# A change to a kernel

A Trainium2 kernel in raw Bass. Each change is traced through the code before it is run; then its result is given, and at the end why.

## The inputs

From the reference program:

~~~python
D_MODEL = 2048
BATCH = 1
SEQ = 256
DEPTH = 1
CHUNK = 64
HEAD_DIM = 64
SWA_HEADS = (D_MODEL // 2) // HEAD_DIM
SWA_KV_HEADS = 2
SWA_GROUP = SWA_HEADS // SWA_KV_HEADS
WINDOW = 128
WINDOW_CHUNKS = WINDOW // CHUNK
BAND = WINDOW_CHUNKS * CHUNK
SB_HEADS = (D_MODEL // 2) // HEAD_DIM
SB_BLOCK = 128
NUM_BUCKETS = 32
MAX_DISTANCE = 128
W_QA = SWA_HEADS * HEAD_DIM
W_KVA = SWA_KV_HEADS * HEAD_DIM
W_SB = SB_HEADS * HEAD_DIM
MIX_WIDTH = W_QA + W_SB
IN_WIDTH = W_QA + 2 * W_KVA + 3 * W_SB
SPLITS = (W_QA, W_QA + W_KVA, W_QA + 2 * W_KVA, W_QA + 2 * W_KVA + W_SB, W_QA + 2 * W_KVA + 2 * W_SB)
D_FF = -(-8 * D_MODEL // (3 * 256)) * 256
N_MOD = 6
EPS = 1e-6
kernel_name = "hybrid_swa_sink_stickbreak_adaln_block"
_drawn_inputs = setup_inputs
def setup_inputs(seed: int = 0) -> dict:
    key = jax.random.key(seed)
    ks = jax.random.split(key, 20)
    f32 = jnp.float32
    nrm = lambda k, shape, s: jax.random.normal(k, shape, f32) * s
    return {
        "x": nrm(ks[0], (BATCH, SEQ, D_MODEL), 1.0),
        "c": nrm(ks[1], (BATCH, D_MODEL), 1.0),
        "w_ada": nrm(ks[2], (DEPTH, D_MODEL, N_MOD * D_MODEL), 0.5 * D_MODEL ** -0.5),
        "b_ada": nrm(ks[3], (DEPTH, N_MOD * D_MODEL), 0.01),
        "g_mix": 1.0 + nrm(ks[4], (DEPTH, D_MODEL), 0.02),
        "w_in": nrm(ks[5], (DEPTH, D_MODEL, IN_WIDTH), D_MODEL ** -0.5),
        "b_in": nrm(ks[6], (DEPTH, IN_WIDTH), 0.02),
        "rel_bias": nrm(ks[7], (NUM_BUCKETS, SWA_HEADS), 0.5),
        "sinks": nrm(ks[8], (DEPTH, SWA_HEADS), 1.0),
        "g_out_a": 1.0 + nrm(ks[9], (DEPTH, W_QA), 0.02),
        "g_out_b": 1.0 + nrm(ks[10], (DEPTH, W_SB), 0.02),
        "w_o": nrm(ks[11], (DEPTH, MIX_WIDTH, D_MODEL), MIX_WIDTH ** -0.5),
        "b_o": nrm(ks[12], (DEPTH, D_MODEL), 0.02),
        "g_ffn": 1.0 + nrm(ks[13], (DEPTH, D_MODEL), 0.02),
        "w_gate": nrm(ks[14], (DEPTH, D_MODEL, D_FF), D_MODEL ** -0.5),
        "w_up": nrm(ks[15], (DEPTH, D_MODEL, D_FF), D_MODEL ** -0.5),
        "w_down": nrm(ks[16], (DEPTH, D_FF, D_MODEL), D_FF ** -0.5),
        "g_final": 1.0 + nrm(ks[17], (D_MODEL,), 0.02),
    }
def setup_inputs(seed=0):
    import zlib
    import numpy as np
    out = dict(_drawn_inputs(seed))
    spreads = {}
    factors = {'b_ada': 3.798,
     'g_mix': 8.0,
     'b_in': 3.714,
     'sinks': 8.0,
     'g_out_a': 8.0,
     'g_out_b': 8.0,
     'b_o': 8.0,
     'g_ffn': 8.0,
     'g_final': 2.838}
    for name, (base, spread) in spreads.items():
        noise = np.random.default_rng([zlib.crc32(name.encode()), seed]).standard_normal(out[name].shape)
        drawn = base * np.exp(spread * noise) if base else spread * noise
        out[name] = __import__('jax').numpy.asarray(drawn.astype(out[name].dtype))
    for name, factor in factors.items():
        out[name] = (out[name] * factor).astype(out[name].dtype)
    return out
~~~

## The kernel

This version passes the check below. Parts that the changes do not touch are left out, as marked.

~~~python
from contextlib import ExitStack
import math
import numpy as np
import concourse.bass as bass
from concourse import mybir
F32 = mybir.dt.float32
F32R = mybir.dt.float32r
BF16 = mybir.dt.bfloat16
ALU = mybir.AluOpType
ACT = mybir.ActivationFunctionType
P = 128
D = 2048
TOK = 256
NBLK = TOK // P
KC = D // P
FF = 5632
FC = FF // P
HEADS = 16
DH = 64
EPS = 1e-6
VECS = 89
SCALE = DH ** -0.5
# ... lines 23 to 26 left out
QA, KA, VA, QS, KS, VS = 0, 1024, 1152, 1280, 2304, 3328
N = 512
HALF = 1024
# ... lines 30 to 39 stand in the diff
F_SLOTS = 16
DOWN_BASE = MAIN + F_ITERS * F_SLOTS
DOWN_SLOTS = FC // 2
ADA_RING1 = 8
# ... lines 44 to 78 stand in the diff
            return stack.enter_context(nc.sbuf_tensor(name, shape, dt))
        def sem(name):
            return ctx.enter_context(nc.semaphore(name))
        resid = sb("resid", [P, NBLK, D])
        with ExitStack() as s:
            table_rows = sb("table_rows", [P, HEADS, 2 * P], F32, s)
        with ExitStack() as s:
            gfin = sb("gfin", [P, D], F32, s)
# ... lines 87 to 91 left out
        act_hi = sb("act_hi", [P, KC, TOK], F32R)
        act_lo = sb("act_lo", [P, KC, TOK], F32R)
# ... lines 94 to 96 left out
        acc = sb("acc", [P, 2, HALF])
        ada = sb("ada", [P, ADA_RING, HALF])
        stage = sb("stage", [P, 2, N])
        ident = sb("ident", [P, P])
        ones = sb("ones", [P, P])
        cols = sb("cols", [P, P])
        mods = sb("mods", [P, 6, KC])
        c_act = sb("c_act", [P, KC])
        scale1 = sb("scale1", [P, KC])
        scale2 = sb("scale2", [P, KC])
        qbias = sb("qbias", [P, 16])
        ssq = sb("ssq", [P, 5, NBLK, 4])
        stat = sb("stat", [P, 30])
        with ExitStack() as a:
            with ExitStack() as s:
                ada1 = sb("ada1", [P, ADA_RING1, HALF], F32, s)
# ... lines 113 to 121 left out
                bo = sb("bo", [P, D], F32, s)
            oA = sb("oA", [P, NBLK, HEADS, DH], F32, a)
            with ExitStack() as s:
                oB = sb("oB", [P, NBLK, HEADS, DH], F32, s)
            qA = sb("qA", [P, 8, TOK], F32, a)
            prob = sb("prob", [P, Z, 3 * P], F32, a)
            probT = sb("probT", [P, Z, 3 * P], F32, a)
# ... lines 129 to 132 left out
            bias = sb("bias", [P, HEADS, 2 * P], F32, a)
            with ExitStack() as s:
                yT = sb("yT", [P, KC, TOK], F32, s)
# ... lines 136 to 139 left out
            gate1 = sb("gate1", [P, D], F32, a)
            bvS = sb("bvS", [P, HALF], F32, a)
            bvA = sb("bvA", [P, P], F32, a)
            gated = sb("gated", [P, N], F32, a)
# ... lines 144 to 147 left out
            sink = sb("sink", [P, HEADS], F32, a)
# ... lines 149 to 159 left out
        gemm = ctx.enter_context(nc.psum_tensor("gemm", [P, 4, N], F32))
        zb = ctx.enter_context(nc.psum_tensor("zb", [P, Z, N], F32))
        tb = ctx.enter_context(nc.psum_tensor("tb", [P, N], F32))
# ... lines 163 to 165 left out
        vb_in = sem("vb_in")
        raw_in = [sem(f"raw_in{i}") for i in range(RING)]
        ada1_in = [sem(f"ada1_in{i}") for i in range(ADA_RING1)]
        ada_in = [sem(f"ada_in{i}") for i in range(ADA_RING)]
        hi_made = sem("hi_made")
        lo_made = sem("lo_made")
        slot_used = sem("slot_used")
        act_evicted = sem("act_evicted")
        dve_evicted = sem("dve_evicted")
        acc_clear = sem("acc_clear")
        acc_seed = sem("acc_seed")
        ada_used = sem("ada_used")
        tb_full = sem("tb_full")
        tb_empty = sem("tb_empty")
        zb_full = sem("zb_full")
        zb_empty = sem("zb_empty")
# ... lines 182 to 185 left out
        ssq_made = sem("ssq_made")
        mean_made = sem("mean_made")
        lns_made = sem("lns_made")
        inv_made = sem("inv_made")
        diag_made = sem("diag_made")
# ... lines 191 to 193 left out
        scale_made = sem("scale_made")
        part_full = sem("part_full")
        part_hi = sem("part_hi")
        part_lo = sem("part_lo")
# ... lines 198 to 206 left out
        valued = sem("valued")
        kept = sem("kept")
# ... lines 209 to 215 stand in the diff
        up_free = sem("up_free")
        hid_high = sem("hid_high")
        stage_free = sem("stage_free")
        gate2_made = sem("gate2_made")
# ... lines 220 to 225 stand in the diff
        stored = sem("stored")
        N_IN = len(GROUPS_IN)
        V_IN = [g for g, s in enumerate(GROUPS_IN) if s[2] == "N"]
        A_IN = [g for g, s in enumerate(GROUPS_IN) if s[2] == "T"]
        PAIRS_X, PAIRS_O = KC // 2, 4
        PART_A, PART_B, PART_2 = PAIRS_X, PAIRS_X + PAIRS_O, PAIRS_X + 2 * PAIRS_O
        ACT_MAIN = len(A_IN) + 1
        DVE_MAIN = len(V_IN) + 1 + 8
# ... lines 234 to 241 left out
        def banks(g):
            return 2 * (g % 2)
        block = ctx.enter_context(nc.Block())
        @block.sync
        def _(sp):
            sp.dma_start(ident[:], ident_c).then_inc(vecs_in, 16)
            rows = lambda v: v.rearrange("l (r p) -> (l r) p", p=P)
            row = 0
# ... lines 250 to 254 left out
            def load_first(k, q, kc):
                sp.dma_start(ada1[:, k % ADA_RING1, :], w_ada[:, kc, bass.ds(q * HALF, HALF)]
                             ).then_inc(ada1_in[k % ADA_RING1], 16)
            for k in range(ADA_RING1):
                load_first(k, 0, k)
            for dst, src in ((tri[:], tri_c), (causal, causal_c), (flip[:], flip_c), (band[:], band_c),
                             (onehot[:], onehot_c), (rel_sb[:], rel_bias)):
# ... lines 262 to 277 stand in the diff
                    sp.wait_ge(lo_made, t - RING + 1)
                r = t % RING
                if g == 0:
                    src = w_in[:, 4 * s:4 * s + 4, KA:KA + 2 * P]
                    dst = raw[:, r, :].rearrange("p (k n) -> p k n", k=4)
                elif g < N_IN:
                    col = GROUPS_IN[g][1]
                    src = w_in[:, 2 * s:2 * s + 2, col:col + N]
                    dst = raw[:, r, :].rearrange("p (k n) -> p k n", k=2)
                else:
                    half, n = divmod(g - N_IN, 4)
                    src = w_o[:, 8 * half + 2 * s:8 * half + 2 * s + 2, n * N:(n + 1) * N]
                    dst = raw[:, r, :].rearrange("p (k n) -> p k n", k=2)
                sp.dma_start(dst, src).then_inc(raw_in[r], 16)
            def load_ada(k):
                q, kc = 4 + k // KC, k % KC
                if k >= ADA_RING:
# ... lines 295 to 316 stand in the diff
                        w, s = (w_gate, k) if k < 8 else (w_up, k - 8)
                        sp.wait_ge(lo_made, i * F_SLOTS + (MAIN + first * F_SLOTS + k - RING + 1))
                        sp.dma_start(raw[:, k % RING, :].rearrange("p (k n) -> p k n", k=2),
                                     w[:, 2 * s:2 * s + 2, bass.ds(i * N + first * N, N)]
                                     ).then_inc(raw_in[k % RING], 16)
# ... lines 322 to 337 left out
            for h in range(2):
                for b, made in enumerate((fin_made, fin1_made)):
                    sp.wait_ge(made, h + 1)
                    sp.dma_start(out_d[:, b, h * HALF:(h + 1) * HALF], fin[:, b, h * HALF:(h + 1) * HALF]).then_inc(stored, 16)
            sp.wait_ge(stored, 16 * 2 * NBLK)
        @block.gpsimd
        def _(pool):
# ... lines 345 to 350 stand in the diff
                    pool.wait_ge(tb_full, fills_until(*{4: ("gate1", 1), 5: ("gate1", 3)}.get(q - 2, ("col", q - 2))))
                nc.gpsimd.memset(acc[:, q % 2, :], 0.0).then_inc(acc_clear, 1)
                pool.wait_ge(acc_clear, q + 1)
# ... lines 354 to 360 stand in the diff
            pe.wait_ge(vecs_in, 16 * 10)
            tr(tb[:, 0:VECS], vecs[0:VECS, :], ident[0:VECS, 0:VECS]).then_inc(tb_full, 1)
            pe.wait_ge(const_in, 16 * 6)
            mm(zb[0:HEADS, 0, 0:REL + 1], rel_sb[:], onehot[:], start=True, stop=True).then_inc(zb_full, 1)
            for j in range(PAIRS_X):
# ... lines 366 to 370 left out
                for cc in range(2):
                    for b in range(NBLK):
                        last = mm(zb[:, (1 + j) % Z, cc * TOK + b * P:cc * TOK + (b + 1) * P],
# ... lines 374 to 378 left out
            for j in range(HEADS // 2):
# ... lines 380 to 382 left out
                mm(zb[:, bank, :], ident_bf[:], band_bf[:].unsqueeze(1).broadcast_to([P, 2, 2 * P]),
                   start=False, stop=True).then_inc(zb_full, 1)
            def sum_cols(q):
                for n in range(8):
                    last = mm(tb[:, n:n + 1], acc[:, q % 2, n * P:(n + 1) * P], ones[:, 0:1],
# ... lines 388 to 397 stand in the diff
                        o = gemm[:, banks(g) + b, 0:width] if width == N else gemm[:, banks(g) + 1, b * width:(b + 1) * width]
                        a_hi, a_lo = hi[:, kc, b * P:(b + 1) * P], lo[:, kc, b * P:(b + 1) * P]
                        h = w_hi[:, r, wbase + j * wstep:wbase + j * wstep + width]
                        l = w_lo[:, r, wbase + j * wstep:wbase + j * wstep + width]
                        st = first and j == 0 and (width == N or b == 0)
# ... lines 403 to 406 left out
            def columns_out(g, r, kcs, first, last_kc, hi, lo, ntiles=4, wstep=N):
                for j, kc in enumerate(kcs):
                    for n in range(ntiles):
# ... lines 410 to 415 left out
                        end = mm(o, l, hi[:, kc, :], start=False, stop=(last_kc and j == len(kcs) - 1), skip_group_check=True)
                return end
            def slot(t):
                g, s, n = group_at(t)
                if s == 0:
# ... lines 421 to 426 stand in the diff
                r = t % RING
                if g == 0:
                    kcs = range(4 * s, 4 * s + 4)
                    columns_out(g, r, kcs, s == 0, s == n - 1, act_hi, act_lo, 1, 2 * P)
                    end = tokens_out(g, r, kcs, s == 0, s == n - 1, act_hi, act_lo, P, wbase=P, wstep=2 * P)
                elif g < N_IN:
                    f = columns_out if GROUPS_IN[g][2] == "T" else tokens_out
                    end = f(g, r, range(2 * s, 2 * s + 2), s == 0, s == n - 1, act_hi, act_lo)
                else:
                    hi, lo = (oTa_hi, oTa_lo) if g < N_IN + 4 else (oTb_hi, oTb_lo)
                    end = tokens_out(g, r, range(2 * s, 2 * s + 2), s == 0, s == n - 1, hi, lo)
                end.then_inc(slot_used, 1)
# ... lines 439 to 467 left out
            def step2(n):
# ... lines 469 to 475 left out
                else:
# ... lines 477 to 479 left out
                    mm(z[:, TOK:3 * P], tri[:], pr[:, TOK:3 * P], start=False, stop=True,
                       skip_group_check=True).then_inc(second, 1)
# ... lines 482 to 499 left out
            def t_job(i, kind, j):
                pe.wait_ge(tb_empty, T0 + i)
                if kind == "gate1":
                    q = 4 + j // 2
                    pe.wait_ge(ada_used, (q + 1) * KC)
                    last = mm(tb[:], ones[:], acc[:, q % 2, (j % 2) * N:(j % 2 + 1) * N], start=True, stop=True)
                elif kind == "col":
                    pe.wait_ge(ada_used, (j + 1) * KC)
# ... lines 508 to 520 stand in the diff
                for n in heads_at(t, STEP2):
                    step2(n)
                for n in heads_at(t, 0):
# ... lines 524 to 542 stand in the diff
                        pe.wait_ge(gate_free, i + 1)
                    if k == 8:
                        pe.wait_ge(up_free, i + 1)
                    if k < 8:
                        pe.wait_ge(part_lo, PART_2 + k + 1)
                    pe.wait_ge(lo_made, i * F_SLOTS + (MAIN + k + 1))
                    s = k % 8
# ... lines 550 to 556 stand in the diff
                   start=True, stop=True).then_inc(gate2_made, 1)
            pe.wait_ge(stage_free, F_ITERS + 1)
            with pe.Fori(0, 2) as i:
# ... lines 560 to 567 left out
        def _(act):
            A = nc.scalar.activation
# ... lines 570 to 596 left out
            for j in range(PAIRS_X):
                act.wait_ge(zb_full, 2 + j)
                A(yT[:, 2 * j:2 * j + 2, :], zb[:, (1 + j) % Z, :].rearrange("p (a b) -> p a b", a=2),
                  ACT.Copy).then_inc(zb_empty, 1)
            for j in range(HEADS // 2):
# ... lines 602 to 610 stand in the diff
                for cc in range(2):
                    k = 2 * pair + cc
                    A(stage[:, j % 2, cc * TOK:(cc + 1) * TOK], src(cc), ACT.Identity, scale=scale[:, k:k + 1],
                      bias=0.0 if shift is None else shift[:, k:k + 1]).then_inc(part_full, 1)
                act.wait_ge(part_full, 2 * j + 2)
                if release is not None:
                    act.sem_inc(release, 1)
                A(hi[:, 2 * pair:2 * pair + 2, :], stage[:, j % 2, :].rearrange("p (a b) -> p a b", a=2),
                  ACT.Copy).then_inc(part_hi, 1)
            def high(r, loaded, used):
                act.wait_ge(raw_in[r], loaded)
# ... lines 622 to 636 stand in the diff
                    return
                dst, first = {"qA0": (qA, 0), "qA1": (qA, 4), "kS0": (kS0, 0), "qS0": (qS0, 0),
                              "kS1": (kS1, 0), "qS1": (qS1, 0)}[name]
                for n in range(4):
                    src = gemm[:, banks(g) + n // 2, (n % 2) * TOK:(n % 2 + 1) * TOK]
                    col = 4 * int(name[-1]) + n
                    if name[0] == "q":
                        b = qbias[:, (8 if name[1] == "A" else 0) + col:(8 if name[1] == "A" else 0) + col + 1]
                        last = A(dst[:, first + n, :], src, ACT.Identity, bias=b, scale=SCALE)
                    else:
                        last = A(dst[:, first + n, :], src, ACT.Identity, bias=cols[:, 72 + col:73 + col])
                last.then_inc(act_evicted, 1)
# ... lines 649 to 663 left out
            def t_take(i, kind, j):
# ... lines 665 to 669 left out
                else:
                    base, g0, hi = (PART_A, 48, oTa_hi) if kind == "oA" else (PART_B, 56, oTb_hi)
                    if kind == "oB" and j == 0:
                        act.wait_ge(slot_used, IN_SLOTS)
                    split_pair(base + j, j, lambda cc: tb[:, cc * TOK:(cc + 1) * TOK], cols[:, g0:g0 + 8], None, hi, tb_empty)
            sums = 2
            def squares(row, b, src, col=0, out=junk):
                nonlocal sums
                act.wait_ge(ssq_made, sums)
# ... lines 679 to 691 stand in the diff
                    act.wait_ge(sink_ready, 1)
                    A(sink_part[:], sink_part[:], ACT.Exp).then_inc(sink_exped, 1)
# ... lines 694 to 719 stand in the diff
                    high(t % RING, i * (4 * F_SLOTS) + 16 * (t // RING + 1), i * F_SLOTS + (t - RING + 1))
                    if k == 7:
                        act.wait_ge(slot_used, i * F_SLOTS + (MAIN + 8))
                        act.wait_ge(stage_free, i + 1)
                        A(stage[:], gemm[:, 0:2, :], ACT.Silu).then_inc(gate_free, 1)
# ... lines 725 to 727 left out
            for j in range(4):
                act.wait_ge(gate2_made, 4)
                last = A(acc[:, j // 2, (j % 2) * N:(j % 2 + 1) * N], zb[:, j, :] if j < Z else tb[:], ACT.Copy)
# ... lines 731 to 750 left out
        def _(dve):
            V = nc.vector
            links = 0
            norms = 0
            def link(ins):
                nonlocal links
# ... lines 757 to 771 stand in the diff
            dve.wait_ge(c_made, 3)
            def add_tile(q, kc, w, first_wait, before):
                if kc == 0:
                    dve.wait_ge(acc_seed, first_wait)
                else:
                    dve.wait_ge(ada_used, before)
                V.scalar_tensor_tensor(acc[:, q % 2, :], w, c_act[:, kc:kc + 1], acc[:, q % 2, :],
                                       ALU.mult, ALU.add).then_inc(ada_used, 1)
# ... lines 780 to 783 left out
            V.tensor_copy(ident_bf[:], ident[:]).then_inc(cast_made, 1)
            V.tensor_copy(causal_bf[:], causal).then_inc(cast_made, 1)
            V.tensor_copy(band_bf[:], band[:]).then_inc(cast_made, 1)
            dve.wait_ge(ssq_made, 2)
# ... lines 788 to 803 stand in the diff
                    dve.wait_ge(slot_used, used)
                V.tensor_tensor(w_lo[:, r, :], raw[:, r, :], w_hi[:, r, :].bitcast(F32), ALU.subtract).then_inc(lo_made, 1)
            def low_pair(j, pair, hi, lo):
# ... lines 807 to 819 stand in the diff
                    else:
                        dst, col = (vS0, 0) if g == 5 else (vS1, N)
                        last = V.tensor_tensor(dst[:, b, :], gemm[:, banks(g) + b, :], bvS[:, col:col + N], ALU.add)
# ... lines 823 to 831 stand in the diff
            def shift(n):
                dve.wait_ge(scored, n + 1)
                z, pr = zb[:, n % Z, :], prob[:, n % Z, :]
                if n < HEADS:
# ... lines 836 to 843 left out
            def softplus_max(n):
                dve.wait_ge(logged, n - HEADS + 1)
                pr = prob[:, n % Z, :]
                V.tensor_tensor(pr, zb[:, n % Z, 0:3 * P], pr, ALU.max).then_inc(broken, 1)
            def keep(n):
# ... lines 849 to 872 stand in the diff
                    dve.wait_ge(exped, HEADS)
                    V.tensor_tensor(sink_part[:], negmax[:], sink[:].unsqueeze(2).broadcast_to([P, HEADS, NBLK]),
                                    ALU.add).then_inc(sink_ready, 1)
                    dve.wait_ge(sink_exped, 1)
                    link(V.tensor_tensor(den[:], den[:], sink_part[:], ALU.add))
                    link(V.reciprocal(den[:], den[:]))
                    for b in range(NBLK):
# ... lines 880 to 905 stand in the diff
            link(V.tensor_reduce(stat[:, 18:20], ssq[:, 3, :, :], mybir.AxisListType.X, ALU.add))
# ... lines 907 to 916 stand in the diff
                        t = MAIN + first * F_SLOTS + k + AHEAD
                        low(t % RING, i * F_SLOTS + (t + 1), i * F_SLOTS + (t - RING + 1))
# ... lines 919 to 964 left out
    ident = (i == j).astype(f)
# ... lines 966 to 996 left out
~~~

## The check

Each version is built for the chip and then run in the instruction-level simulator with its race detector on. The run must end, and the outputs must be finite and agree with the reference within bounds. A version can fail by a data race, a semaphore race, a deadlock, NaN or inf, wrong values, a read of memory that it has not written, or a refusal by the build. The simulator fills memory that was never written with NaN and refuses most reads of bytes that still belong to an earlier tile. The race detector takes semaphore waits and drains, with what follows from them, as order. Queue order serves between TensorE's matmuls and transposes, except in the row-tile case below; on another engine it does not order a compute instruction's write after an earlier compute instruction's read, whatever the distance. It also counts as data races, when nothing orders them, two engines on one PSUM bank and 32-partition quadrant, reads included; two matmuls from different row tiles of one tiling mode into one bank and quadrant; and two Pool instructions in which different Q7 cores both read or both write the same 16 partitions, the cores being counted from each operand's start partition. A wait on an engine's compute instruction covers its earlier compute instructions. Most reads of SBUF or PSUM bytes last written under another tensor's name are refused, padding included.

## Change 1, to the kernel above

~~~diff
--- before.py
+++ after.py
@@ -30,10 +30,14 @@
 GROUPS_IN = [("kvA", KA, "kv", 4), ("qA0", QA, "T", 8), ("qA1", QA + N, "T", 8),
              ("kS0", KS, "T", 8), ("qS0", QS, "T", 8), ("vS0", VS, "N", 8),
              ("kS1", KS + N, "T", 8), ("qS1", QS + N, "T", 8), ("vS1", VS + N, "N", 8)]
-FIRST = [sum(g[3] for g in GROUPS_IN[:i]) for i in range(len(GROUPS_IN) + 1)]
-IN_SLOTS = FIRST[-1]
+IN_SLOTS = sum(g[3] for g in GROUPS_IN)
 OUT_SLOTS = 2 * 4 * 4
 MAIN = IN_SLOTS + OUT_SLOTS
+EARLY = 6
+ORDER = ([(0, 0), (0, 1)] + [(1, s) for s in range(4)] + [(0, 2), (0, 3)] + [(1, s) for s in range(4, 8)]
+         + [(g, s) for g in range(2, len(GROUPS_IN)) for s in range(GROUPS_IN[g][3])]
+         + [(len(GROUPS_IN) + n, s) for n in range(OUT_SLOTS // 4) for s in range(4)])
+END = [max(t for t in range(MAIN) if ORDER[t][0] == g) + 1 for g in range(len(GROUPS_IN) + OUT_SLOTS // 4)]
 RING = 4
 AHEAD = 3
 F_ITERS = FF // N
@@ -44,35 +48,40 @@
 ADA_RING = 2
 ADA_ITERS = 8
 Z = 3
-START = [13 + 2 * n for n in range(16)] + [45 + 2 * n for n in range(8)] + [63, 65, 66, 68, 70, 71, 73, 75]
-LATE = 24
+START = [13 + 2 * n for n in range(16)] + [45 + 2 * n for n in range(8)] + [64, 66, 68, 70, 72, 74, 75, 77]
 STEP2, STEP3 = 3, 5
 def heads_at(slot, lag):
     return [n for n in range(2 * HEADS) if START[n] + lag == slot]
 def group_at(slot):
-    for g in range(len(GROUPS_IN)):
-        if slot < FIRST[g + 1]:
-            return g, slot - FIRST[g], GROUPS_IN[g][3]
-    s = slot - IN_SLOTS
-    return len(GROUPS_IN) + s // 4, s % 4, 4
+    g, s = ORDER[slot]
+    return g, s, GROUPS_IN[g][3] if g < len(GROUPS_IN) else 4
+def ended_in(slot, kinds):
+    return [g for g, group in enumerate(GROUPS_IN) if END[g] == slot + 1 and group[2] in kinds]
+def ada_tiles(slot):
+    double = (8, 11, 86, 88, 90, 92)
+    n = slot - EARLY + sum(d < slot for d in double)
+    return [k for k in range(n, n + 1 + (slot in double)) if k < 6 * KC]
 T_JOBS = ([(21, "gate1", 0), (22, "gate1", 1), (37, "gate1", 2), (38, "gate1", 3), (53, "col", 6)]
-          + [(55 + j, "oA", j) for j in range(4)] + [(72, "col", 7)]
-          + [(83, "oB", j) for j in range(4)] + [(88, "col", 8), (99, "col", 9)])
+          + [(56 + j, "oA", j) for j in range(4)]
+          + [(70, "oB", 0), (72, "col", 7), (74, "oB", 1), (77, "oB", 2), (83, "oB", 3), (88, "col", 8), (96, "col", 9)])
 T0 = 5
 def t_jobs_after(slot):
     return [(i, kind, j) for i, (at, kind, j) in enumerate(T_JOBS) if at == slot]
 def fills_until(kind, index):
     return T0 + next(i for i, job in enumerate(T_JOBS) if job[1:] == (kind, index)) + 1
 OA_DONE_SLOT = 53
-OB_DONE_SLOT = 82
-BO_SLOT = 64
+OB_DONE_SLOT = 83
+MEAN_LAG, INV_LAG, REFINE_LAG = 2, 3, 4
+BO_SLOT = 62
+SCALE2_SLOT = 98
+X2_AT = {90: [0, 1], 94: [2, 3], 98: [4, 5]}
 def build(nc, x, c, w_ada, b_ada, g_mix, w_in, b_in, rel_bias, sinks, g_out_a, g_out_b, w_o, b_o,
           g_ffn, w_gate, w_up, w_down, g_final, ident_c, flip_c, tri_c, causal_c, band_c, onehot_c, out):
     x_d = x.rearrange("b (t p) d -> p (b t) d", p=P)
     out_d = out.rearrange("b (t p) d -> p (b t) d", p=P)
     w_ada, w_in, w_o, w_gate, w_up, w_down = (
         w.rearrange("l (k p) n -> p (l k) n", p=P) for w in (w_ada, w_in, w_o, w_gate, w_up, w_down))
-    def over_partitions(row_ap, n):
+    def over_partitions(row_ap):
         return row_ap.partition_broadcast(P)
     with ExitStack() as ctx:
         def sb(name, shape, dt=F32, stack=ctx):
@@ -209,7 +218,6 @@
         sink_ready = sem("sink_ready")
         sink_exped = sem("sink_exped")
         o_scaled = sem("o_scaled")
-        o_normed = sem("o_normed")
         bo_in = sem("bo_in")
         chained = sem("chained")
         gate_free = sem("gate_free")
@@ -220,6 +228,8 @@
         gate2_kept = sem("gate2_kept")
         down_free = sem("down_free")
         norm_made = sem("norm_made")
+        bo_step = sem("bo_step")
+        x2_scaled = sem("x2_scaled")
         fin1_made = sem("fin1_made")
         gfin_in = sem("gfin_in")
         fin_made = sem("fin_made")
@@ -262,16 +272,6 @@
                 sp.dma_start(dst, src).then_inc(const_in, 16)
             for b in range(NBLK):
                 sp.dma_start(resid[:, b, :], x_d[:, b, :]).then_inc(x_in, 16)
-            with sp.Fori(0, 3) as i:
-                for k in range(KC):
-                    sp.wait_ge(ada_used, i * KC + (k + 1))
-                    load_first(k, i + (k + 8) // KC, (k + 8) % KC)
-            for k in range(ADA_RING1):
-                sp.wait_ge(ada_used, 3 * KC + k + 1)
-                load_first(k, 3, k + 8)
-            sp.dma_start(bvS[:], over_partitions(b_in[0, VS:VS + 1024], 1024)).then_inc(vb_in, 16)
-            sp.dma_start(bvA[:], over_partitions(b_in[0, VA:VA + P], P)).then_inc(vb_in, 16)
-            sp.dma_start(sink[:], over_partitions(sinks[0, :], HEADS)).then_inc(vb_in, 16)
             def load_raw(t):
                 g, s, _ = group_at(t)
                 if t >= RING:
@@ -295,22 +295,38 @@
                     sp.wait_ge(ada_used, 64 + k - ADA_RING + 1)
                 sp.dma_start(ada[:, k % ADA_RING, :], w_ada[:, kc, q * HALF:(q + 1) * HALF]
                              ).then_inc(ada_in[k % ADA_RING], 16)
-            for t in range(RING + AHEAD):
+            with sp.Fori(0, 2) as i:
+                for k in range(KC):
+                    sp.wait_ge(ada_used, i * KC + (k + 1))
+                    load_first(k, i + (k + 8) // KC, (k + 8) % KC)
+            for t in range(RING):
                 load_raw(t)
-            load_ada(0)
-            load_ada(1)
-            for t in range(MAIN):
-                if t + 2 < 6 * KC:
-                    load_ada(t + 2)
+            for n in range(2 * KC + ADA_RING1, 4 * KC):
+                sp.wait_ge(ada_used, n - ADA_RING1 + 1)
+                load_first(n, n // KC, n % KC)
+                if 4 * KC - 7 <= n < 4 * KC - 3:
+                    load_raw(RING + n - (4 * KC - 7))
+            sp.dma_start(bvS[:], over_partitions(b_in[0, VS:VS + 1024])).then_inc(vb_in, 16)
+            sp.dma_start(bvA[:], over_partitions(b_in[0, VA:VA + P])).then_inc(vb_in, 16)
+            sp.dma_start(sink[:], over_partitions(sinks[0, :])).then_inc(vb_in, 16)
+            for t in range(2 * RING, EARLY + RING + AHEAD):
+                load_raw(t)
+                if t < 2 * RING + ADA_RING:
+                    load_ada(t - 2 * RING)
+            for t in range(EARLY, MAIN):
+                for k in ada_tiles(t):
+                    if k + ADA_RING < 6 * KC:
+                        load_ada(k + ADA_RING)
                 if t + RING + AHEAD < MAIN:
                     load_raw(t + RING + AHEAD)
-                if t == FIRST[1] + AHEAD:
+                if t == END[0] + AHEAD:
                     sp.wait_ge(act_evicted, 1)
                     sp.dma_start(kA[DH:P, 0, :], kA[0:DH, 0, :]).then_inc(kA_in, 16)
                     sp.dma_start(kA[0:DH, 1, :], kA[DH:P, 1, :]).then_inc(kA_in, 16)
-                if t == BO_SLOT - 4:
+                if t == BO_SLOT:
                     sp.wait_ge(tb_full, fills_until("oA", 3))
-                    sp.dma_start(bo[:], over_partitions(b_o[0, :], D)).then_inc(bo_in, 16)
+                    sp.wait_ge(ssq_made, 4)
+                    sp.dma_start(bo[:], over_partitions(b_o[0, :])).then_inc(bo_in, 16)
             def gate_up(first, end, half):
                 with sp.Fori(0, end - first) as i:
                     for k in range(F_SLOTS):
@@ -345,6 +361,13 @@
             nc.gpsimd.memset(ones[:], 1.0).then_inc(fills_made, 1)
             nc.gpsimd.memset(negones[:], -1.0).then_inc(fills_made, 1)
             for q in range(12):
+                if q == 9:
+                    pool.wait_ge(bo_in, 16)
+                    pool.wait_ge(tb_empty, fills_until("gate1", 3))
+                    nc.gpsimd.tensor_tensor(bo[:], bo[:], gate1[:], ALU.mult).then_inc(bo_step, 1)
+                    pool.wait_ge(bo_step, 1)
+                    for b in range(NBLK):
+                        nc.gpsimd.tensor_tensor(resid[:, b, :], resid[:, b, :], bo[:], ALU.add).then_inc(bo_step, 1)
                 if 2 <= q < 6:
                     pool.wait_ge(tb_full, q)
                 elif q >= 6:
@@ -354,7 +377,7 @@
                 pool.dma_start(acc[0:1, q % 2, :], b_ada[:, q * HALF:(q + 1) * HALF]).then_inc(acc_seed, 16)
                 pool.wait_ge(acc_seed, 16 * (q + 1))
             pool.wait_ge(slot_used, DOWN_BASE)
-            pool.dma_start(gfin[:], over_partitions(g_final, D)).then_inc(gfin_in, 16)
+            pool.dma_start(gfin[:], over_partitions(g_final)).then_inc(gfin_in, 16)
         @block.tensor
         def _(pe):
             mm, tr = nc.tensor.matmul, nc.tensor.transpose
@@ -388,10 +411,12 @@
                               start=True, stop=True, skip_group_check=True)
                 return last
             pe.wait_ge(fills_made, 2)
-            for q in range(4):
+            def first_sum(q):
                 pe.wait_ge(ada_used, (q + 1) * KC)
                 pe.wait_ge(tb_empty, q + 1)
                 sum_cols(q).then_inc(tb_full, 1)
+            for q in range(3):
+                first_sum(q)
             def tokens_out(g, r, kcs, first, last_kc, hi, lo, width=N, base=0, wbase=0, wstep=N):
                 for j, kc in enumerate(kcs):
                     for b in range(NBLK):
@@ -421,6 +446,8 @@
                     wait_banks(pe, g)
                 if g == 0:
                     pe.wait_ge(part_lo, 2 * s + 2)
+                if g == 1:
+                    pe.wait_ge(part_lo, s + 1)
                 if g >= N_IN and (g - N_IN) % 4 == 0:
                     pe.wait_ge(part_lo, (PART_A if g == N_IN else PART_B) + s + 1)
                 pe.wait_ge(lo_made, t + 1)
@@ -508,13 +535,30 @@
                     last = sum_cols(j)
                 else:
                     o = (oA if kind == "oA" else oB)[:].rearrange("p b h d -> p b (h d)")
-                    pe.wait_ge(o_normed, 1 if kind == "oA" else 2)
+                    if kind == "oA":
+                        pe.wait_ge(o_scaled, 1)
+                    else:
+                        pe.wait_ge(kept, HEADS + 4 * (j + 1))
                     for cc in range(2):
                         for b in range(NBLK):
                             last = tr(tb[:, cc * TOK + b * P:cc * TOK + (b + 1) * P],
                                       o[:, b, (2 * j + cc) * P:(2 * j + cc + 1) * P], ident[:])
                 last.then_inc(tb_full, 1)
-            for t in range(MAIN):
+            def x2_transposed(j):
+                pe.wait_ge(dve_evicted, DVE_MAIN - 3 + j // 2)
+                if j < Z:
+                    pe.wait_ge(kept, 2 * HEADS)
+                else:
+                    pe.wait_ge(zb_empty, PAIRS_X + 8 + j - Z + 1)
+                for cc in range(2):
+                    for b in range(NBLK):
+                        last = tr(zb[:, j % Z, cc * TOK + b * P:cc * TOK + (b + 1) * P],
+                                  resid[:, b, (2 * j + cc) * P:(2 * j + cc + 1) * P], ident[:])
+                last.then_inc(zb_full, 1)
+            for t in range(EARLY):
+                slot(t)
+            first_sum(3)
+            for t in range(EARLY, MAIN):
                 slot(t)
                 for n in heads_at(t, STEP3):
                     value(n)
@@ -524,19 +568,13 @@
                     score(n)
                 for i, kind, j in t_jobs_after(t):
                     t_job(i, kind, j)
-            for j in range(PAIRS_X):
-                if j == 0:
-                    pe.wait_ge(diag_made, 4)
-                if j < Z:
-                    pe.wait_ge(kept, 2 * HEADS)
-                else:
-                    pe.wait_ge(zb_empty, PAIRS_X + 8 + j - Z + 1)
-                for cc in range(2):
-                    for b in range(NBLK):
-                        last = mm(zb[:, j % Z, cc * TOK + b * P:cc * TOK + (b + 1) * P],
-                                  resid[:, b, (2 * j + cc) * P:(2 * j + cc + 1) * P], diag[:, b, :],
-                                  start=True, stop=True, skip_group_check=True)
-                last.then_inc(zb_full, 1)
+                for j in X2_AT.get(t, []):
+                    x2_transposed(j)
+            for j in (6, 7):
+                x2_transposed(j)
+            pe.wait_ge(diag_made, 4)
+            pe.wait_ge(zb_empty, PAIRS_X + 8 + PAIRS_X)
+            mm(zb[:, 0, 0:TOK], ones[:], gated[:, 0:TOK], start=True, stop=True).then_inc(zb_full, 1)
             with pe.Fori(0, F_ITERS) as i:
                 for k in range(F_SLOTS):
                     if k == 0:
@@ -550,7 +588,6 @@
                     columns_out(k // 8, k % RING, range(2 * s, 2 * s + 2), s == 0, s == 7, act_hi, act_lo
                                 ).then_inc(slot_used, 1)
             pe.wait_ge(ada_used, 12 * KC)
-            pe.wait_ge(zb_empty, 3 * PAIRS_X)
             pe.wait_ge(tb_empty, T0 + len(T_JOBS))
             for j in range(4):
                 mm(zb[:, j, :] if j < Z else tb[:], ones[:], acc[:, j // 2, (j % 2) * N:(j % 2 + 1) * N],
@@ -602,9 +639,11 @@
                 act.wait_ge(zb_full, 2 + PAIRS_X + j)
                 A(bias[:, 2 * j:2 * j + 2, :], zb[:, (1 + PAIRS_X + j) % Z, :].rearrange("p (a b) -> p a b", a=2),
                   ACT.Copy).then_inc(zb_empty, 1)
-            for q in range(4):
+            def first_take(q):
                 act.wait_ge(tb_full, 2 + q)
                 A(mods[:, q // 2, (q % 2) * 8:(q % 2 + 1) * 8], tb[:, 0:8], ACT.Copy).then_inc(tb_empty, 1)
+            for q in range(2):
+                first_take(q)
             def split_pair(j, pair, src, scale, shift, hi, release=None):
                 if j >= 2:
                     act.wait_ge(part_lo, j - 1)
@@ -622,15 +661,24 @@
                 if used is not None:
                     act.wait_ge(slot_used, used)
                 A(w_hi[:, r, :], raw[:, r, :], ACT.Copy).then_inc(hi_made, 1)
-            for t in range(AHEAD):
-                high(t, 16, None)
+            def high_main(t):
+                high(t % RING, 16 * (t // RING + 1), t - RING + 1 if t >= RING else None)
+            for t in range(RING):
+                high_main(t)
+            first_take(2)
             act.wait_ge(scale_made, 1)
-            for j in range(PAIRS_X):
+            for j in range(PAIRS_X // 2):
+                split_pair(j, j, lambda cc: yT[:, 2 * j + cc, :], scale1, mods[:, 0, :], act_hi)
+            for t in range(RING, EARLY + AHEAD):
+                high_main(t)
+            first_take(3)
+            act.wait_ge(scale_made, 2)
+            for j in range(PAIRS_X // 2, PAIRS_X):
                 split_pair(j, j, lambda cc: yT[:, 2 * j + cc, :], scale1, mods[:, 0, :], act_hi)
             def evict(g):
                 kind = GROUPS_IN[g][2]
                 name = GROUPS_IN[g][0]
-                act.wait_ge(slot_used, FIRST[g + 1])
+                act.wait_ge(slot_used, END[g])
                 if kind == "kv":
                     A(kA[0:DH, 0, :], gemm[0:DH, 0, 0:TOK], ACT.Identity, bias=cols[0:DH, 88:89])
                     A(kA[DH:P, 1, :], gemm[DH:P, 0, 0:TOK], ACT.Identity, bias=cols[DH:P, 88:89]).then_inc(act_evicted, 1)
@@ -679,13 +727,19 @@
                 sums += 1
                 A(out[:, 0:src.shape[1]], src, ACT.Square,
                   accum_out=ssq[:, row, b, col:col + 1]).then_inc(ssq_made, 1)
-            for u in range(MAIN):
-                t = u + AHEAD
-                high(t % RING, 16 * (t // RING + 1), t - RING + 1 if t >= RING else None)
+            def x2_take(j):
+                act.wait_ge(zb_full, 2 + PAIRS_X + HEADS // 2 + j - 1)
+                A(yT[:, 2 * j:2 * j + 2, :], zb[:, j % Z, :].rearrange("p (a b) -> p a b", a=2), ACT.Copy).then_inc(zb_empty, 1)
+            def x2_squares(n):
+                act.wait_ge(dve_evicted, DVE_MAIN - 3 + n)
+                for b in range(NBLK):
+                    squares(3, b, resid[:, b, n * N:(n + 1) * N], n, probT[:].rearrange("p z j -> p (z j)"))
+            for u in range(EARLY, MAIN):
+                high_main(u + AHEAD)
                 for n in heads_at(u, STEP2):
                     weights_out(n)
-                if u + 1 in FIRST and GROUPS_IN[FIRST.index(u + 1) - 1][2] != "N":
-                    evict(FIRST.index(u + 1) - 1)
+                for g in ended_in(u, ("kv", "T")):
+                    evict(g)
                 for n in heads_at(u, 0):
                     (softmax_exp if n < HEADS else softplus)(n)
                 if u == OA_DONE_SLOT:
@@ -694,26 +748,30 @@
                     act.wait_ge(o_scaled, 1)
                     for b in range(NBLK):
                         squares(1, b, oA[:, b, :, :].rearrange("p h d -> p (h d)"))
+                if u == OA_DONE_SLOT + INV_LAG:
                     first_inv_rms(1)
                 if u == OB_DONE_SLOT:
                     act.wait_ge(kept, 2 * HEADS)
                     for b in range(NBLK):
                         squares(2, b, oB[:, b, :, :].rearrange("p h d -> p (h d)"))
+                if u == OB_DONE_SLOT + INV_LAG:
                     first_inv_rms(2)
                 for i, kind, j in t_jobs_after(u):
                     t_take(i, kind, j)
-                if u >= IN_SLOTS + 16 and (u - IN_SLOTS) % 4 == 3:
-                    n = (u - IN_SLOTS - 16) // 4
-                    act.wait_ge(dve_evicted, DVE_MAIN - 3 + n)
-                    for b in range(NBLK):
-                        squares(3, b, resid[:, b, n * N:(n + 1) * N], n)
+                for j in X2_AT.get(u, []):
+                    x2_take(j)
+                if u > OB_DONE_SLOT + 1 and u in (END[g] for g in range(N_IN + 4, N_IN + 7)):
+                    x2_squares((u - IN_SLOTS - 20) // 4)
+            x2_squares(3)
+            x2_take(6)
             first_inv_rms(3)
+            x2_take(7)
             nc.scalar.preload_act_table(ACT.Silu)
-            act.wait_ge(scale_made, 2)
             for j in range(PAIRS_X):
-                act.wait_ge(zb_full, 2 + 2 * PAIRS_X + j)
-                split_pair(PART_2 + j, j, lambda cc: zb[:, j % Z, cc * TOK:(cc + 1) * TOK], scale2, mods[:, 3, :],
-                           act_hi, zb_empty)
+                for k in (2 * j, 2 * j + 1):
+                    act.wait_ge(x2_scaled, k + 1)
+                    last = A(act_hi[:, k, :], yT[:, k, :], ACT.Identity, bias=mods[:, 3, k:k + 1])
+                last.then_inc(part_hi, 1)
             with act.Fori(0, F_ITERS) as i:
                 for k in range(F_SLOTS):
                     t = MAIN + k + AHEAD
@@ -757,15 +815,19 @@
                 links += 1
                 ins.then_inc(chained, 1)
                 dve.wait_ge(chained, links)
-            def inv_rms(s, sums, width):
+            def mean_square(s, sums, width):
+                V.tensor_scalar(stat[:, s:s + 2], sums, 1.0 / width, EPS, ALU.mult, ALU.add).then_inc(mean_made, 1)
+            def refine(s):
                 nonlocal norms
                 norms += 1
                 v, y, t = (stat[:, s + 2 * j:s + 2 * j + 2] for j in range(3))
-                V.tensor_scalar(v, sums, 1.0 / width, EPS, ALU.mult, ALU.add).then_inc(mean_made, 1)
                 dve.wait_ge(inv_made, norms)
                 link(V.scalar_tensor_tensor(t, y, -0.5, y, ALU.mult, ALU.mult))
                 link(V.tensor_tensor(t, t, v, ALU.mult))
                 link(V.scalar_tensor_tensor(v, t, 1.5, y, ALU.add, ALU.mult))
+            def inv_rms(s, sums, width):
+                mean_square(s, sums, width)
+                refine(s)
             dve.sem_inc(up_free, 1)
             dve.sem_inc(stage_free, 1)
             dve.sem_inc(down_free, 4)
@@ -788,16 +850,6 @@
             inv_rms(0, ssq[:, 0, :, 0], D)
             for b in range(NBLK):
                 V.tensor_scalar(diag[:, b, :], ident[:], stat[:, b:b + 1], None, ALU.mult).then_inc(diag_made, 1)
-            for q in range(1, 4):
-                dve.wait_ge(acc_seed, 16 * (q + 1))
-                with dve.Fori(0, KC // ADA_RING1) as i:
-                    for k in range(ADA_RING1):
-                        dve.wait_ge(ada1_in[k], i * 16 + 16 * (q * KC // ADA_RING1 + 1))
-                        dve.wait_ge(ada_used, i * ADA_RING1 + (q * KC + k))
-                        V.scalar_tensor_tensor(acc[:, q % 2, :], ada1[:, k, :], c_act[:, bass.ds(i * ADA_RING1 + k, 1)],
-                                               acc[:, q % 2, :], ALU.mult, ALU.add).then_inc(ada_used, 1)
-            dve.wait_ge(tb_empty, T0)
-            V.scalar_tensor_tensor(scale1[:], mods[:, 1, :], 1.0, cols[:, 16:32], ALU.add, ALU.mult).then_inc(scale_made, 1)
             def low(r, made, used):
                 dve.wait_ge(hi_made, made)
                 if used is not None:
@@ -807,13 +859,40 @@
                 dve.wait_ge(part_hi, j + 1)
                 V.tensor_tensor(lo[:, 2 * pair:2 * pair + 2, :], stage[:, j % 2, :].rearrange("p (a b) -> p a b", a=2),
                                 hi[:, 2 * pair:2 * pair + 2, :].bitcast(F32), ALU.subtract).then_inc(part_lo, 1)
+            def low_main(t):
+                low(t % RING, t + 1, t - RING + 1 if t >= RING else None)
+            def scale_first(h):
+                dve.wait_ge(tb_empty, T0 - 1 + h)
+                V.scalar_tensor_tensor(scale1[:, 8 * h:8 * h + 8], mods[:, 1, 8 * h:8 * h + 8], 1.0,
+                                       cols[:, 16 + 8 * h:24 + 8 * h], ALU.add, ALU.mult).then_inc(scale_made, 1)
+            for q in range(1, 3):
+                dve.wait_ge(acc_seed, 16 * (q + 1))
+                with dve.Fori(0, KC // ADA_RING1) as i:
+                    for k in range(ADA_RING1):
+                        dve.wait_ge(ada1_in[k], i * 16 + 16 * (q * KC // ADA_RING1 + 1))
+                        dve.wait_ge(ada_used, i * ADA_RING1 + (q * KC + k))
+                        V.scalar_tensor_tensor(acc[:, q % 2, :], ada1[:, k, :], c_act[:, bass.ds(i * ADA_RING1 + k, 1)],
+                                               acc[:, q % 2, :], ALU.mult, ALU.add).then_inc(ada_used, 1)
             for t in range(AHEAD):
-                low(t, t + 1, None)
-            for j in range(PAIRS_X):
+                low_main(t)
+            for k in range(KC):
+                dve.wait_ge(ada1_in[k % ADA_RING1], 16 * ((3 * KC + k) // ADA_RING1 + 1))
+                add_tile(3, k, ada1[:, k % ADA_RING1, :], 16 * 4, 3 * KC + k)
+                if k == 0:
+                    scale_first(0)
+                if k == 1:
+                    low_main(AHEAD)
+                if 3 <= k < 3 + PAIRS_X // 2:
+                    low_pair(k - 3, k - 3, act_hi, act_lo)
+                if k >= 8 and k % 2 == 0:
+                    low_main(RING + (k - 8) // 2)
+            low_main(EARLY + AHEAD - 1)
+            scale_first(1)
+            for j in range(PAIRS_X // 2, PAIRS_X):
                 low_pair(j, j, act_hi, act_lo)
             dve.wait_ge(vb_in, 48)
             def evict(g):
-                dve.wait_ge(slot_used, FIRST[g + 1])
+                dve.wait_ge(slot_used, END[g])
                 for b in range(NBLK):
                     if g == 0:
                         last = V.tensor_tensor(vA[:, b, :], gemm[:, 1, b * P:(b + 1) * P], bvA[:], ALU.add)
@@ -823,9 +902,13 @@
                 last.then_inc(dve_evicted, 1)
             def add_output(g):
                 n = (g - N_IN) % 4
-                dve.wait_ge(slot_used, IN_SLOTS + 4 * (g - N_IN + 1))
+                dve.wait_ge(slot_used, END[g])
+                if g == N_IN:
+                    dve.wait_ge(bo_step, 3)
+                s = 6 if g < N_IN + 4 else 12
                 for b in range(NBLK):
-                    link(V.tensor_tensor(gated[:], gemm[:, banks(g) + b, :], gate1[:, n * N:(n + 1) * N], ALU.mult))
+                    link(V.scalar_tensor_tensor(gated[:], gemm[:, banks(g) + b, :], stat[:, s + b:s + b + 1],
+                                                gate1[:, n * N:(n + 1) * N], ALU.mult, ALU.mult))
                     rs = resid[:, b, n * N:(n + 1) * N]
                     link(V.tensor_tensor(rs, rs, gated[:], ALU.add))
                 dve.sem_inc(dve_evicted, 1)
@@ -849,24 +932,15 @@
                 dve.wait_ge(valued, n + 1)
                 o, h = (oA, n) if n < HEADS else (oB, n - HEADS)
                 V.tensor_copy(o[:, :, h, :], zb[:, n % Z, 3 * P:4 * P].rearrange("p (b d) -> p b d", b=NBLK)).then_inc(kept, 1)
-            for u in range(MAIN):
-                t = u + AHEAD
-                low(t % RING, t + 1, t - RING + 1 if t >= RING else None)
-                for n in heads_at(u, STEP3 + 1):
-                    if n < LATE:
-                        keep(n)
+            for u in range(EARLY, MAIN):
+                low_main(u + AHEAD)
+                for n in heads_at(u, STEP3):
+                    keep(n)
                 for n in heads_at(u, 1):
                     if n >= HEADS:
                         softplus_max(n)
-                if u < 6 * KC:
-                    q = 4 + u // KC
-                    dve.wait_ge(ada_in[u % ADA_RING], 16 * (u // ADA_RING + 1))
-                    add_tile(q, u % KC, ada[:, u % ADA_RING, :], 16 * (q + 1), 4 * KC + u)
-                if u + 1 in FIRST and GROUPS_IN[FIRST.index(u + 1) - 1][2] != "T":
-                    evict(FIRST.index(u + 1) - 1)
-                for n in heads_at(u, STEP3):
-                    if n >= LATE:
-                        keep(n)
+                for g in ended_in(u, ("kv", "N")):
+                    evict(g)
                 for n in heads_at(u, 0):
                     shift(n)
                 if u == OA_DONE_SLOT:
@@ -880,26 +954,22 @@
                         last = V.tensor_tensor(oA[:, b, :, :], oA[:, b, :, :],
                                                den[:, :, b:b + 1].broadcast_to([P, HEADS, DH]), ALU.mult)
                     last.then_inc(o_scaled, 1)
-                    dve.wait_ge(ssq_made, 4)
-                    inv_rms(6, ssq[:, 1, :, 0], HALF)
-                    for b in range(NBLK):
-                        last = V.tensor_scalar(oA[:, b, :, :], oA[:, b, :, :], stat[:, 6 + b:7 + b], None, ALU.mult)
-                    last.then_inc(o_normed, 1)
-                if u == OB_DONE_SLOT:
-                    dve.wait_ge(ssq_made, 6)
-                    inv_rms(12, ssq[:, 2, :, 0], HALF)
-                    for b in range(NBLK):
-                        last = V.tensor_scalar(oB[:, b, :, :], oB[:, b, :, :], stat[:, 12 + b:13 + b], None, ALU.mult)
-                    last.then_inc(o_normed, 1)
-                if u == BO_SLOT:
-                    dve.wait_ge(bo_in, 16)
-                    dve.wait_ge(tb_empty, fills_until("gate1", 3))
-                    link(V.tensor_tensor(bo[:], bo[:], gate1[:], ALU.mult))
-                    for b in range(NBLK):
-                        link(V.tensor_tensor(resid[:, b, :], resid[:, b, :], bo[:], ALU.add))
+                for done, row, s in ((OA_DONE_SLOT, 1, 6), (OB_DONE_SLOT, 2, 12)):
+                    if u == done + MEAN_LAG:
+                        dve.wait_ge(ssq_made, 2 * row + 2)
+                        mean_square(s, ssq[:, row, :, 0], HALF)
+                    if u == done + REFINE_LAG:
+                        refine(s)
+                for k in ada_tiles(u):
+                    q = 4 + k // KC
+                    dve.wait_ge(ada_in[k % ADA_RING], 16 * (k // ADA_RING + 1))
+                    add_tile(q, k % KC, ada[:, k % ADA_RING, :], 16 * (q + 1), 4 * KC + k)
                 for i, kind, j in t_jobs_after(u):
                     if kind in ("oA", "oB"):
                         low_pair((PART_A if kind == "oA" else PART_B) + j, j, *((oTa_hi, oTa_lo) if kind == "oA" else (oTb_hi, oTb_lo)))
+                if u == SCALE2_SLOT:
+                    dve.wait_ge(tb_empty, T0 + len(T_JOBS))
+                    V.scalar_tensor_tensor(scale2[:], mods[:, 4, :], 1.0, cols[:, 32:48], ALU.add, ALU.mult).then_inc(scale_made, 1)
                 if u >= IN_SLOTS and (u - IN_SLOTS) % 4 == 3:
                     add_output(group_at(u)[0])
             dve.wait_ge(ssq_made, 6 + 8)
@@ -907,10 +977,25 @@
             inv_rms(18, stat[:, 18:20], D)
             for b in range(NBLK):
                 V.tensor_scalar(diag[:, b, :], ident[:], stat[:, 18 + b:19 + b], None, ALU.mult).then_inc(diag_made, 1)
-            dve.wait_ge(tb_empty, T0 + len(T_JOBS))
-            V.scalar_tensor_tensor(scale2[:], mods[:, 4, :], 1.0, cols[:, 32:48], ALU.add, ALU.mult).then_inc(scale_made, 1)
+            dve.wait_ge(scale_made, 3)
+            dve.wait_ge(zb_full, 2 + PAIRS_X + HEADS // 2 + PAIRS_X)
+            def scaled(j):
+                dve.wait_ge(zb_empty, PAIRS_X + 8 + j + 1)
+                for k in (2 * j, 2 * j + 1):
+                    V.scalar_tensor_tensor(yT[:, k, :], yT[:, k, :], scale2[:, k:k + 1], zb[:, 0, 0:TOK],
+                                           ALU.mult, ALU.mult).then_inc(x2_scaled, 1)
+            def low_x2(j):
+                dve.wait_ge(part_hi, PART_2 + j + 1)
+                dve.wait_ge(x2_scaled, 2 * j + 2)
+                for k in (2 * j, 2 * j + 1):
+                    last = V.scalar_tensor_tensor(act_lo[:, k, :], yT[:, k, :], mods[:, 3, k:k + 1],
+                                                  act_hi[:, k, :].bitcast(F32), ALU.add, ALU.subtract)
+                last.then_inc(part_lo, 1)
+            scaled(0)
             for j in range(PAIRS_X):
-                low_pair(PART_2 + j, j, act_hi, act_lo)
+                if j + 1 < PAIRS_X:
+                    scaled(j + 1)
+                low_x2(j)
             def gate_up(first, end, half):
                 with dve.Fori(0, end - first) as i:
                     for k in range(F_SLOTS):
~~~

### Trace

1. The hunks, in order.
- Constants: `FIRST` is replaced by `ORDER`/`END`; new `EARLY = 6`. `START` and `T_JOBS` change; the lags, `SCALE2_SLOT`, `X2_AT`, `ada_tiles` and `ended_in` are new.
- Semaphores: `o_normed` goes; `bo_step` and `x2_scaled` come.
- SP: `ada1`, `raw`, `ada`, `bvS` and `bo` loads are reordered.
- Pool: `bo*gate1` and the `resid` add move here.
- PE: `first_sum(3)` goes after slot 5; oB transposes wait on `kept`; x2 is transposed plainly into `zb` during the main loop, then `ones` x `gated` goes into `zb` bank 0.
- ACT: split halves, `x2_take` into `yT`, squares into `probT`, a new final `act_hi` loop.
- DVE: q=3 interleaved with the low parts, `stat` folded into `add_output`, new `scaled`/`low_x2`.

2. `ORDER`: g0 holds slots 0, 1, 6, 7; g1 holds 2-5 and 8-11. So `END[0]=8`, `END[1]=12`, `END[8]=68`, `END[9]=72`, `END[13]=88`, `END[16]=100`. g0 and g1 accumulate together, but `banks` gives 0-1 and 2-3, so neither start flag touches the other's bank. Slot 1 reads pairs 2-3 and waits `part_lo` 4; slots 2-5 wait 1-4; slot 6 waits 6. The counts fit.

3. Can the opening deadlock? DVE finishes q=2 (`ada_used` 48) and `low_main(0..2)`. ACT takes q0 and q1, makes high 0-3, then takes q2, so `tb_empty` reaches 4. `scale_first(0)` waits `T0-1=4`, and `low_pair(0..3)` run at k=3..6. SP at n=60 waits `ada_used` 53, then `load_raw(7)` waits `lo_made` 4, given at k=1. `low_main(4)` at k=8 needs `slot_used` 1, and slot 0 needs `part_lo` 2, given at k=4. `low_main(7)` needs `slot_used` 4, and slot 3 needs `lo_made` 4. `low_main(8)` needs slot 4, which needs `lo_made` 5. Raw 8 waits `lo_made` 5, also given at k=8. Then PE runs `first_sum(3)`, ACT takes it (`tb_empty` 5), and `scale_first(1)` passes. No cycle.

4. Ada tiles: at t=6 k=0; t=8 gives 2, 3; t=11 gives 6, 7; from 12 on k=t-4. Slot 35 gives 31, before job (37). Slot 67 gives 63, before col 7 at 72. Slots 86, 88, 90 and 92 are double, so t=92 gives 91, 92 and t=95 gives 95; col 9 at 96 needs exactly that. SP's `load_ada(k+2)` waits `ada_used` 64+k+1, the tile of the same slot. Closed.

5. Pool and `bo`: SP waits for the last oA transpose and `ssq_made` 4, which covers ACT's two squares of oA. Pool waits `bo_in` and gate1's last take, multiplies, waits `bo_step` 1, then adds to both halves of `resid`. Operands are all SBUF and start at partition 0, so the same core serves the same partitions. DVE waits `bo_step` 3 before its first `resid` add. The `bo` block at `q == 9` needs only slot 62 done, and the tiles of that pass start at k=80, slot 84. Closed.

6. Output norms: for oA, mean at 55, ACT inverse at 56, refine at 57, first use at 71. For oB: 85, 86, 87, first use at u=87, where refine stands earlier in the loop body, and its last `link` waits. The per-token factor commutes with the product over features, so folding it is algebraically right. oB job j reads heads 4j..4j+3 and waits `kept` 16+4(j+1). Right.

7. PE then reads `gated[:, 0:TOK]` after `diag_made` 4, while DVE writes `diag`. Is `diag` a view of `gated`? The declaring lines are left out, so this stays unsettled and carries no weight.

8. Late `yT` writes: the tensors that share its space are partly left out. Before the first transpose PE waits `kept` 32, so all heads are done by then. Whether that covers ACT's write depends on ACT waiting for that transpose, which leads to step 9.

9. The `zb_full` counts. PE increments once for the table matmul (1), `PAIRS_X` = 8 times for x (9), and `HEADS // 2` = 8 times for bias (17). ACT's earlier waits agree: `2 + j` for x pair j, `2 + PAIRS_X + j` = 10+j for bias pair j. The next fill, `x2_transposed(0)`, makes 18. The removed code waited `2 + 2 * PAIRS_X + j` = 18+j for the same position. The new line is
`act.wait_ge(zb_full, 2 + PAIRS_X + HEADS // 2 + j - 1)`, which is 2+8+8+j-1 = 17+j.
For j=0 that is 17, met since the bias setup. For j=1 it is 18, which is transpose 0; for j=7, 24, which is transpose 6. Does any other fill come in between to make the count right? Scores, step2 and values use `scored`, `second` and `valued`. DVE's final wait is `2 + PAIRS_X + HEADS // 2 + PAIRS_X` = 26: 17, plus 8 transposes, plus the `ones` product. That confirms pair j ends at 18+j. The ACT wait is one short for every j.

10. Does something else order ACT after the transpose? At u=90 ACT runs `high_main(93)`, waiting `slot_used` 90, the end of slot 89. PE runs `slot(90)` and only afterwards `x2_transposed(0)`. `x2_squares(0)` at u=88 waits `dve_evicted` 8, which the transpose itself also waits for. No job or head falls at slot 90 that ACT waits on. So `A(yT[:, 0:2, :], zb[:, 0, :])` and the four `tr` into `zb[:, 0, ...]` are unordered: PE writes and ACT reads the same bank and all quadrants. The Trainium skill's PSUM page says such a pair raises `PSUM_COLLISION` and that access must be guarded by bank and quadrant.

11. Pair 1 at u=90: ACT waits 18, the end of transpose 0, while transpose 1 writes bank 1. Also unordered. Pair 7 waits 24 against the needed 25. PE's reuse wait, `zb_empty` 16+j-2 for j>=3, counts takes that may precede their fill, so it protects nothing either. No hang arises: the waits are only too weak. ACT may copy old `zb` data, finite leftovers of head work, so wrong values would follow too.

12. Remaining places: `scaled(j)` waits `zb_empty` 16+j+1, the take of pair j, and `scale_made` 3. `low_x2` waits `part_hi` and `x2_scaled` 2j+2. `SCALE2_SLOT` 98 waits all jobs, the last at 96. `X2_AT` pairs wait `dve_evicted` 8 + j//2, matching 512-column quarters. These fit.

13. Ranking: the short wait in `x2_take` lacks an ordering edge on every schedule, first at pair 0 in slot 90. Wrong values could only follow it, and the startup shows no deadlock before it. The forecast is a data race on the `zb` bank between TensorE's transpose and ScalarE's copy.

Verdict before the run: it fails with a data race (chance of passing: 4 in 100).

### Result

The version failed with a data race.

~~~text
PsumBankConflict: PSUM bank conflict (core 0): Activation READ(zb) and the earlier PE WRITE(zb) both use PSUM bank 4, partitions 0-31, and nothing orders them: the earlier instruction is PE instruction #2198 and engine Activation is only synchronized with PE instructions through #2182.
Prior Instruction I-4004 :  PE Matmult out=[dt.float32@zb_set+384:[[1536, 128], [1, 128]]] in=[dt.float32@ident_set:[[128, 128], [1, 128]], dt.float32@resid_set+2176:[[4096, 128], [1, 128]]] start_tensor_calc=True stop_tensor_calc=True is_transpose=True tile_size=(128, 128) tile_position=(0, 0)  update:S[zb_full]++1
Current Instruction I-6004 : ACT Activation wait:S[zb_full]>=17 out=[dt.float32@yT_set:[[4096, 128], [1, 512]]] in=[dt.float32@zb_set:[[1536, 128], [1, 512]], 0, 1, 0] func=ActivationFunctionType.Copy  update:S[zb_empty]++1
~~~

## Trying a fix

Steps 9 and 10 found it. The current instruction is `x2_take(0)` with `wait:S[zb_full]>=17`; the prior one, PE I-4004, is its fourth transpose, raising `zb_full` to 18. PE instructions are #2198, against #2182 synchronized. The removed wait's base 18 shows the count needed.

~~~diff
--- before.py
+++ after.py
@@ -729,5 +729,5 @@
                   accum_out=ssq[:, row, b, col:col + 1]).then_inc(ssq_made, 1)
             def x2_take(j):
-                act.wait_ge(zb_full, 2 + PAIRS_X + HEADS // 2 + j - 1)
+                act.wait_ge(zb_full, 2 + PAIRS_X + HEADS // 2 + j)
                 A(yT[:, 2 * j:2 * j + 2, :], zb[:, j % Z, :].rearrange("p (a b) -> p a b", a=2), ACT.Copy).then_inc(zb_empty, 1)
             def x2_squares(n):
~~~

Take j now waits for 18+j, exactly its own transpose; the reuse waits on `zb_empty` and DVE's 26 already match. The stronger wait might deadlock, but transposes 3 to 7 need only takes 0 to 4, and `x2_squares` comes before take 6 without needing it. Left-out declarations, likely placing `yT` over finished head operands and `diag` in `gated`, remain the chief risk. Chance of passing: 90 in 100.

The patched version passed the check.

The run confirms the count 18+j for all eight takes in the simulator; the patched version was not run on a chip. The patch cures the fault and adds no order beyond each take after its own fill, so nothing of the change is given up. No other printed wait on `zb_full` is short. The forecast's placing of `yT` and `diag` is a guess at left-out lines, marked as likely; the pass shows only that the check finds no fault there.

## Why change 1 failed

The deciding rule comes from the check's text and the Trainium skill's PSUM page: two engines on one PSUM bank and quadrant need an order between them. Before the change, the ACT loop that split the same pairs out of `zb` waited `2 + 2 * PAIRS_X + j`, which is 18+j, and so supplied it.

A chip can be harmed: the PSUM page reports `PSUM_COLLISION` with wrong read data when the accesses overlap, and a copy that runs early takes old `zb` contents.

The trace in hindsight. The forecast of the trace was right, and by the real cause. Steps 9 and 10 decided it and hold.

Step 8 is false in "depends on ACT waiting for that transpose": ACT itself runs `act.wait_ge(kept, 2 * HEADS)` at slot 83, before its first late `yT` copy at slot 90, so that wait already orders the copy after all 32 heads. Steps 7 and 8 rested partly on left-out declarations. The patched version keeps those lines and passes, which settles both doubts for the check.

Step 11 goes too far in saying that PE's `zb_empty` wait "protects nothing either": for j>=3 it still orders fill j after ACT's take j-3, so that refill cannot overtake that read. What it did not show in the failing version is that the take had read a filled bank.

To carry over. When a change moves or rewrites a producer or a consumer under a shared counting semaphore, recount every increment up to and including the fill that each wait needs, and compare the result with each wait on that count, here also the final wait of 26.
